# A change to a kernel

A Trainium2 kernel in raw Bass. Each change is traced through the code before it is run; then its result is given, and at the end why.

## The inputs

From the reference program:

~~~python
D_MODEL = 2048
BATCH = 1
SEQ = 256
DEPTH = 2
N_A = (DEPTH + 1) // 2
N_B = DEPTH - N_A
D_RNN = D_MODEL
LRU_BLOCK = 256
N_BLK = D_RNN // LRU_BLOCK
CONV_W = 4
LRU_C = 8.0
N_HEADS = D_MODEL // 128
NOPE_D = 128
ROPE_D = 64
QK_D = NOPE_D + ROPE_D
V_D = 128
Q_LORA = 512
KV_LORA = 512
ROPE_THETA = 10000.0
Q_BLOCK = 128
D_FF = ((8 * D_MODEL // 3 + 255) // 256) * 256
NORM_EPS = 1e-6
kernel_name = "yoco_rglru_mla_hybrid"
_drawn_inputs = setup_inputs
def setup_inputs(seed: int = 0) -> dict:
    key = jax.random.key(seed)
    ks = jax.random.split(key, 32)
    f32 = jnp.float32
    def w(k, shape, fan_in):
        return jax.random.normal(k, shape, f32) * (fan_in ** -0.5)
    def gain(k, shape):
        return 1.0 + 0.02 * jax.random.normal(k, shape, f32)
    def bias(k, shape):
        return 0.02 * jax.random.normal(k, shape, f32)
    x = jax.random.normal(ks[0], (BATCH, SEQ, D_MODEL), f32)
    offset = jax.random.randint(ks[1], (BATCH, 1), 0, 1024, dtype=jnp.int32)
    positions = offset + jnp.arange(SEQ, dtype=jnp.int32)[None, :]
    u = jax.random.uniform(ks[2], (N_A, D_RNN), f32, minval=0.9, maxval=0.999)
    a0 = u ** (1.0 / LRU_C)
    lru_lambda = jnp.log(a0) - jnp.log1p(-a0)
    return {
        "x": x,
        "positions": positions,
        "norm_mix": gain(ks[3], (DEPTH, D_MODEL)),
        "norm_ffn": gain(ks[4], (DEPTH, D_MODEL)),
        "lru_w_in": w(ks[5], (N_A, D_MODEL, 2 * D_RNN), D_MODEL),
        "lru_b_in": bias(ks[6], (N_A, 2 * D_RNN)),
        "lru_conv_w": w(ks[7], (N_A, CONV_W, D_RNN), CONV_W),
        "lru_conv_b": bias(ks[8], (N_A, D_RNN)),
        "lru_w_gate": w(ks[9], (N_A, N_BLK, LRU_BLOCK, 2 * LRU_BLOCK), LRU_BLOCK),
        "lru_b_gate": bias(ks[10], (N_A, N_BLK, 2 * LRU_BLOCK)),
        "lru_lambda": lru_lambda,
        "lru_w_out": w(ks[11], (N_A, D_RNN, D_MODEL), D_RNN),
        "lru_b_out": bias(ks[12], (N_A, D_MODEL)),
        "kv_norm_in": gain(ks[13], (D_MODEL,)),
        "w_dkv": w(ks[14], (D_MODEL, KV_LORA + ROPE_D), D_MODEL),
        "kv_latent_norm": gain(ks[15], (KV_LORA,)),
        "w_ukv": w(ks[16], (KV_LORA, N_HEADS, NOPE_D + V_D), KV_LORA),
        "k_norm": gain(ks[17], (QK_D,)),
        "w_dq": w(ks[18], (N_B, D_MODEL, Q_LORA), D_MODEL),
        "q_latent_norm": gain(ks[19], (N_B, Q_LORA)),
        "w_uq": w(ks[20], (N_B, Q_LORA, N_HEADS, QK_D), Q_LORA),
        "q_norm": gain(ks[21], (N_B, QK_D)),
        "w_o": w(ks[22], (N_B, N_HEADS * V_D, D_MODEL), N_HEADS * V_D),
        "ffn_w_in": w(ks[23], (DEPTH, D_MODEL, 2 * D_FF), D_MODEL),
        "ffn_w_out": w(ks[24], (DEPTH, D_FF, D_MODEL), D_FF),
    }
def setup_inputs(seed=0):
    import zlib
    import numpy as np
    out = dict(_drawn_inputs(seed))
    spreads = {}
    factors = {'norm_mix': 4.633,
     'norm_ffn': 2.833,
     'lru_b_gate': 8.0,
     'kv_norm_in': 8.0,
     'kv_latent_norm': 8.0,
     'k_norm': 8.0,
     'q_latent_norm': 8.0,
     'q_norm': 8.0,
     'lru_b_out': 2.974}
    for name, (base, spread) in spreads.items():
        noise = np.random.default_rng([zlib.crc32(name.encode()), seed]).standard_normal(out[name].shape)
        drawn = base * np.exp(spread * noise) if base else spread * noise
        out[name] = __import__('jax').numpy.asarray(drawn.astype(out[name].dtype))
    for name, factor in factors.items():
        out[name] = (out[name] * factor).astype(out[name].dtype)
    return out
~~~

## The kernel

This version passes the check below. Parts that the changes do not touch are left out, as marked.

~~~python
from contextlib import ExitStack
import numpy as np
import concourse.bass as bass
from concourse import mybir
F32 = mybir.dt.float32
F32R = mybir.dt.float32r
I32 = mybir.dt.int32
ALU = mybir.AluOpType
ACT = mybir.ActivationFunctionType
AX = mybir.AxisListType
P = 128
SEQ = 256
NT = SEQ // P
D = 2048
KT = D // P
FF = 5632
W = 512
KC = 4
FB = FF // W
NB = D // W
HEADS, NOPE, ROPE, QK, VD = 16, 128, 64, 192, 128
PAIRS = HEADS // 2
# ... lines 23 to 31 left out
C_GEL = C_GATE + 4
C_LOUT = C_GEL + 16
C_UP0 = C_LOUT + 16
C_DOWN0 = C_UP0 + 8 * FB
C_DKV = C_DOWN0 + 4 * FB
C_DQ = C_DKV + 8
C_PAIR = C_DQ + 4
C_WO = C_PAIR + 2 * PAIRS
C_UP1 = C_WO + 16
C_DOWN1 = C_UP1 + 8 * FB
CHUNKS = C_DOWN1 + 4 * FB
DOWN_C = (C_LOUT, C_DOWN0, C_WO, C_DOWN1)
DOWN_G = (4, 2 * FB, 4, 2 * FB)
DOWN_G0 = (0, 4, 4 + 2 * FB, 8 + 2 * FB)
HI0 = {"x": 0, "lru": 16, 0: 80, 1: 96, "mix": 112, 2: 128}
# ... lines 47 to 54 left out
LO_AT = (0, 10, 6, 14)
# ... lines 56 to 58 left out
PASS_UNITS = 2 * FB
DOWN_UNITS = 2 * PASS_UNITS
DOWN_SUMS = (2, 5, 8, 11, 14, 17)
UP_TILES, DOWN_TILES = (0, 1, 2, 3), (0, 2, 1, 3)
SUM_BLOCKS = S_BLOCKS + 2
SUMS = len(S_UNITS) * S_BLOCKS + 2 * len(DOWN_SUMS)
def act_slot(g):
    return 4 * g if g < 2 else 8 + 4 * (g % 2)
# ... lines 67 to 69 left out
def build_program(nc, a, out):
    x, positions = a["x"], a["positions"]
    ctx = ExitStack()
    with ctx:
        def sb(name, shape, dt=F32, stack=ctx):
            return stack.enter_context(nc.sbuf_tensor(name, shape, dt))
        def sem(name):
            return ctx.enter_context(nc.semaphore(name))
# ... lines 78 to 80 left out
        with nc.sbuf_tensor("raw", [P, 4, KC, W], F32) as raw_t:
            pass
        raw_lo_t = sb("raw_lo", [P, 4, KC, W], F32R)
        w_hi_t = sb("w_hi", [P, 4, KC, W], F32R)
        with nc.sbuf_tensor("t_raw", [P, LO_TILES, W], F32) as t_raw:
            pass
        w_lo_t = sb("w_lo", [P, LO_TILES, W], F32R)
        raw, raw_lo, w_hi = ([t[:, s, :, :] for s in range(4)] for t in (raw_t, raw_lo_t, w_hi_t))
        w_lo = [w_lo_t[:, LO_AT[s]:LO_AT[s] + KC, :] for s in range(4)]
# ... lines 90 to 104 left out
        with nc.sbuf_tensor("feat", [P, 4 * FB, SEQ], F32) as feat:
# ... lines 106 to 147 left out
        ps = [ctx.enter_context(nc.psum_tensor(f"bank{i}", [P, W], F32)) for i in range(8)]
        SS_X, SS_D, SS_T, RS = 0, 2, 10, 12
# ... lines 150 to 160 left out
        w_lo_done = sem("w_lo_done")
        chunk_used = sem("chunk_used")
# ... lines 163 to 176 left out
        bout_added = sem("bout_added")
        rstd_done = sem("rstd_done")
        ms_done = sem("ms_done")
        act_hi_done = sem("act_hi_done")
# ... lines 181 to 196 left out
        q_norm = sem("q_norm")
# ... lines 198 to 203 left out
        st_lo = sem("st_lo")
        h_done = sem("h_done")
        hT_mm = sem("hT_mm")
        hT_copied = sem("hT_copied")
        h_sq = sem("h_sq")
# ... lines 209 to 221 left out
        bank_done = sem("bank_done")
        h_shared = sem("h_shared")
        out_ready = sem("out_ready")
# ... lines 225 to 247 left out
        q_rs = sem("q_rs")
# ... lines 249 to 255 left out
        s_max = sem("s_max")
# ... lines 257 to 262 left out
        v_done = sem("v_done")
        o_mm = sem("o_mm")
        o_done = sem("o_done")
# ... lines 266 to 290 left out
        def _(sp_):
            for t in range(NT):
                sp_.dma_start(h[:, t, :], x[0, t * P:(t + 1) * P, :]).then_inc(x_in[t], 16)
            def load(m, s, src, dst=None, in_place=False):
                if not (isinstance(m, int) and m == 0):
                    sp_.wait_ge(chunk_used if in_place else w_lo_done, 4 * m + s - 3)
                sp_.dma_start(raw[s] if dst is None else dst, src).then_inc(raw_in[s], 16)
# ... lines 298 to 302 left out
            for dst, src in vec_loads[9:]:
                sp_.dma_start(dst, src, allow_slow_non_contiguous=True).then_inc(vec_bc_in, 16)
            with sp_.Fori(1, NB) as j:
                for s in range(4):
                    load(j + C_REC // 4, s, tile_rows(w_in, s * KC * P, j * W + D))
            gate_rows = a["lru_w_gate"][0].rearrange("n d e -> (n d) e")
            for s in range(4):
                load(C_GATE // 4, s, tile_rows(gate_rows, s * KC * P, 0))
# ... lines 311 to 322 stand in the diff
                    load(2 * i + ((c0 + u) // 4), u % 4, by_half[:, :, 2 * u:2 * u + 2, at],
                         raw[u % 4].rearrange("p (f k) n -> p f k n", f=2), in_place)
                for u in range(8):
                    unit(0, u, slice(0, W), u >= 4)
# ... lines 327 to 341 stand in the diff
                load((C_DKV + j) // 4, j % 4, src, dst.rearrange("p (k n) -> p k n", k=2), j < 4)
            for s in range(4):
                load(C_DQ // 4, s, tile_rows(a["w_dq"][0], s * KC * P, 0))
            w_ukv = a["w_ukv"].rearrange("c h d -> c (h d)")
            w_uq = a["w_uq"][0].rearrange("c h d -> c (h d)")
            with sp_.Fori(0, PAIRS // 2) as i:
                for u in range(2):
                    load(i + C_PAIR // 4, 2 * u, tile_rows(w_ukv, 0, i * (2 * W) + u * W))
# ... lines 350 to 358 stand in the diff
                sp_.dma_start(out_v[:, :, b * W:(b + 1) * W], h[:, :, b * W:(b + 1) * W]).then_inc(stored, 16)
            for b in range(2, NB):
                for t in range(NT):
                    sp_.wait_ge(out_ready, 2 * b + t - 3)
                    sp_.dma_start(out_v[:, t, b * W:(b + 1) * W], h[:, t, b * W:(b + 1) * W]).then_inc(stored, 16)
            sp_.wait_ge(stored, 16 * (2 + 2 * NT))
        def col(row_tile, c):
            return cols[:, row_tile, c:c + 1]
        def stat(c, n=1):
            return stats[:, c:c + n]
        gain = {"x": G_MIX0, 0: G_FFN0, 1: G_KV, "mix": G_MIX1, 2: G_FFN1}
        def hT_bank(kind, b, q):
            return ps[((4, 5), (6, 7), (0, 2), (1, 3))[b][q // 2] if kind == 1 else 2 * b + q // 2]
        def hT_psum(kind, b, q):
            return hT_bank(kind, b, q)[:, (q % 2) * SEQ:(q % 2 + 1) * SEQ]
        def xT_psum(b, q):
            return ps[4 + q][:, 0:SEQ]
        def lru_bank(idx, q):
            return ps[4 * (idx % 2) + q][:, 0:SEQ]
# ... lines 378 to 415 left out
        def down_sum_no(n):
            half, v = divmod(n, PASS_UNITS)
            return len(DOWN_SUMS) * half + DOWN_SUMS.index(v)
        def down_unit_no(f, n):
# ... lines 420 to 425 stand in the diff
            return w_lo_t[:, 6 * e + 3:6 * e + 6, :]
        @block.scalar
        def _(act):
            A = nc.scalar
            def split(m, s, of_pair=False):
                if isinstance(m, int) and 4 * m + s >= CHUNKS:
                    return
                size = chunk_size(4 * m + s if isinstance(m, int) else s + (C_PAIR if of_pair else 0))
                act.wait_ge(raw_in[s], 16 * m + 16)
                if not (isinstance(m, int) and m == 0):
                    act.wait_ge(chunk_used, 4 * m + s - 3)
                A.activation(flat_chunk(w_hi, s, size), flat_chunk(raw, s, size), ACT.Copy).then_inc(w_hi_done, 1)
            def act_tiles(kind, b):
                if kind != "x":
                    act.wait_ge(hT_mm, kind * NB + b + 1)
                for q in range(4):
                    k = 4 * b + q
                    if kind == "x":
                        act.wait_ge(xT_mm, k + 1)
                    A.activation(act_hi[:, k, :], xT_psum(b, q) if kind == "x" else hT_psum(kind, b, q), ACT.Copy,
                                 scale=col(0, gain[kind] + k)).then_inc(act_hi_done, 1)
                    if kind in (0, 2) and b and q == 1:
                        for n in range(2):
                            i = A.activation(side_a[:, b - 1, n, :], hT_psum(kind, b, n), ACT.Copy,
                                             scale=col(0, gain[kind] + 4 * b + n))
                        i.then_inc(side_copied, 1)
                    if kind == 1 and q % 2:
                        A.activation(feat[:, k - 1:k + 1, :].rearrange("p a b -> p (a b)"), hT_bank(1, b, q)[:, :],
                                     ACT.Copy).then_inc(hT_copied, 1)
            def squares(d, b):
                act.wait_ge(h_done, d * NB + b + 1)
                if d + b:
                    act.wait_ge(h_sq, d * NB + b)
                for t in range(NT):
                    i = A.activation(junk[:, t, :], h[:, t, b * W:(b + 1) * W], ACT.Square,
                                     accum_out=stat(SS_D + NB * t + b))
                i.then_inc(h_sq, 1)
            def stationary(d, g, slot):
                source_ready(act, d, g)
                if d in (1, 3):
                    act.wait_ge(chunk_used, DOWN_C[d] + (2 * g - 2 if g >= 4 else 2 * g - 6))
                elif d == 2:
                    act.wait_ge(chunk_used, DOWN_C[d] - (g == 0))
                else:
                    act.wait_ge(chunk_used, DOWN_C[d] - 3 + g)
                A.activation(act_hi[:, slot:slot + 4, :], feat[:, 4 * (g % FB):4 * (g % FB) + 4, :],
                             ACT.Copy).then_inc(st_hi, 1)
# ... lines 473 to 478 left out
            def split_sums(m, s, q, e, tiles=UP_TILES, g_no=None):
                b21, b12 = tiles[1], tiles[2]
                first = slice(0, b21 + 1, b21)
# ... lines 482 to 504 left out
            def two_pass(f):
                d = 2 * f + 1
                c0 = DOWN_C[d]
                def p1_out(n, half):
                    act.wait_ge(chunk_used, c0 + n + 1)
                    act.wait_ge(h_shared, 2 * f + half)
                    A.activation(gtmp[:, 0, :], banks_of(half == 0)[1][0][:, :], ACT.Copy).then_inc(p1_done, 1)
                for n in range(DOWN_UNITS - 4):
                    half, v = divmod(n, PASS_UNITS)
                    if n == 0:
                        gT_out(FB - 1, FB * (f + 1), ps[0:2])
                    if v == DOWN_SUMS[-1]:
                        p1_out(n, half)
                    if n % 2:
                        stationary(d, (n + 3) // 2, act_slot((n + 3) // 2))
                    if half == 1 and v == 1 and d < 3:
                        squares(d, 0)
# ... lines 522 to 548 stand in the diff
                def following(i, u):
                    i, u = i + u // 4, (u + 4) % 8
                    if isinstance(i, int) and i == FB:
# ... lines 552 to 556 left out
                def body(i, odd):
                    result, shared = banks_of(odd)
# ... lines 559 to 682 left out
            for s in range(16):
                n = C_GEL + s
                if s % 4 == 3:
                    j = s // 4
                    act.wait_ge(chunk_used, n + 1)
# ... lines 688 to 691 left out
                    for q in range(4):
                        A.activation(gi[:, q, :], lru_bank(12 + j, q), ACT.Gelu_apprx_tanh,
                                     bias=col(1, B_IN + 4 * j + q)).then_inc(act_hi_done, 1)
                if s == 12:
                    stationary(0, 0, act_slot(0))
                split((n + 4) // 4, s % 4)
                if s in (0, 1, 4, 5):
# ... lines 699 to 705 stand in the diff
                if j == 0:
                    act_tiles(1, 3)
                    act.wait_ge(hT_copied, 8)
                    act.wait_ge(act_lo_done, LO0[1] + 16)
                act.wait_ge(chunk_used, C_DKV + j + 1)
                for k in (2 * j, 2 * j + 1):
                    A.activation(act_hi[:, k, :], feat[:, k, :], ACT.Copy,
                                 scale=col(0, G_MIX1 + k)).then_inc(act_hi_done, 1)
                if j == 7:
                    act.wait_ge(rstd_done, 2)
                    act.wait_ge(act_lo_done, LO0["mix"] + 16)
                    for t in range(NT):
                        for hf in range(2):
                            A.activation(ckr[:, t, hf * HALF:(hf + 1) * HALF], ps[4 + 2 * hf + t][:, 0:HALF], ACT.Copy,
                                         scale=stat(RS + 4 + t)).then_inc(ckr_done, 1)
# ... lines 721 to 745 left out
            def pair(m, u, live=True, mid=True, old=True, first=False, last=False):
# ... lines 747 to 787 left out
                if old:
                    act.wait_ge(o_mm, p - 1)
                    A.activation(feat[:, bass.ds(2 * p - 4, 2), :], ps[7][:, :].rearrange("p (e s) -> p e s", e=2),
                                 ACT.Copy).then_inc(o_done, 1)
# ... lines 792 to 799 left out
            with act.Fori(1, PAIRS // 2 - 1) as m:
                pair(m, 0)
                pair(m, 1)
# ... lines 803 to 810 stand in the diff
        def _(dve):
            V = nc.vector
            def split(m, s, of_pair=False, to=w_lo):
                if isinstance(m, int) and 4 * m + s >= CHUNKS:
                    return
                size = chunk_size(4 * m + s if isinstance(m, int) else s + (C_PAIR if of_pair else 0))
                dve.wait_ge(w_hi_done, 4 * m + s + 1)
                V.tensor_tensor(flat_chunk(to, s, size), flat_chunk(raw, s, size),
                                flat_chunk(w_hi, s, size).bitcast(F32), ALU.subtract).then_inc(w_lo_done, 1)
# ... lines 820 to 822 left out
            def act_tiles(kind, b):
                for q in range(4):
                    k = 4 * b + q
                    if kind == "x":
                        dve.wait_ge(act_hi_done, k + 1)
                    elif q % 2 == 0:
                        dve.wait_ge(act_hi_done, HI0[kind] + k + 2)
                        if kind == 1:
                            dve.wait_ge(hT_copied, k // 2 + 1)
                        elif b and q == 0:
# ... lines 833 to 846 stand in the diff
                                act_hi[:, slot:slot + 4, :].bitcast(F32), ALU.subtract).then_inc(st_lo, 1)
            def sums(m, s, q, e, tiles=UP_TILES):
                b11, b21, b12, b22 = (raw[s][:, n, :] for n in tiles)
                dve.wait_ge(raw_in[s], 16 * m + 16)
                dve.wait_ge(chunk_used, 4 * m + s - 3)
                t13, t4 = sum_tiles(t_raw, e)[:, 0:2, :], sum_tiles(t_raw, e)[:, 2, :]
                V.tensor_tensor(t13[:, 0, :], b11, b12, ALU.add)
                V.tensor_tensor(t13[:, 1, :], b12, b22, ALU.add).then_inc(t_sum, 1)
                dve.wait_ge(t_sum, 3 * q + 1)
                V.tensor_tensor(b12, t13[:, 0, :], b22, ALU.add).then_inc(t_sum, 1)
                dve.wait_ge(t_sum, 3 * q + 2)
                V.tensor_tensor(t4, b12, b21, ALU.add).then_inc(t_sum, 1)
# ... lines 859 to 879 left out
            def down_sums(f, n):
# ... lines 881 to 893 left out
                V.tensor_tensor(s_raw[:, j, 3, :], a12, s_raw[:, j, 1, :], ALU.add).then_inc(g_sum, 1)
                sums(m, s, down_unit_no(f, n), g_no % 2, DOWN_TILES)
            def down_split(f, n):
# ... lines 897 to 899 left out
                elif down_sum(n):
# ... lines 901 to 903 left out
                    V.tensor_tensor(s_lo[:, j, :, :], s_raw[:, j, :, :], s_hi[:, j, :, :].bitcast(F32),
                                    ALU.subtract).then_inc(g_sum_lo, 1)
# ... lines 906 to 911 stand in the diff
                    n = 4 * f + 2 * half
                    shared_add(banks_of(half == 0)[1], SUM_BLOCKS * f + S_BLOCKS + half,
                               (FB + 2) * f + FB + half)
                    for t in range(NT):
                        hb = h[:, t, (2 * half) * W:(2 * half + 1) * W]
                        V.tensor_tensor(hb, hb, gtmp[:, t, :], ALU.add)
                    for t in range(NT):
# ... lines 919 to 939 stand in the diff
                        if half and d < 3:
                            dve.wait_ge(h_sq, NB * d + 2)
                        shared_to_h(half)
# ... lines 943 to 985 stand in the diff
                                                  in1=gtmp[:, t, :], op0=ALU.mult, op1=ALU.mult)
                def following(i, u):
# ... lines 988 to 997 left out
                def result_out(i, result):
                    dve.wait_ge(chunk_used, 8 * i + (c0 + 8))
# ... lines 1000 to 1009 left out
                def body(i, odd):
                    result, shared = banks_of(odd)
# ... lines 1012 to 1114 left out
            def convolve(j):
                for w in (3, 2, 1, 0):
                    for q in range(4):
                        k = 4 * j + q
                        tap = col(1, CONV_W + KT * w + k)
                        src, dst = utmp[:, q, w:w + SEQ], feat[:, k, :]
# ... lines 1121 to 1180 left out
            def scans(bt):
# ... lines 1182 to 1186 left out
                for k in range(8 * bt, 8 * bt + 8):
                    V.tensor_tensor_scan(feat[:, k, :], feat[:, 32 + k % 8, :], feat[:, 16 + k, :], 0.0,
                                         ALU.mult, ALU.add).then_inc(scan_done, 1)
            for s in range(16):
# ... lines 1191 to 1195 left out
                if s % 4 == 3:
                    j = s // 4
                    dve.wait_ge(act_hi_done, HI0["lru"] + 48 + 4 * (j + 1))
                    dve.wait_ge(scan_done, 4 * (j + 1))
                    y4 = feat[:, 4 * j:4 * j + 4, :]
                    V.tensor_tensor(y4, y4, gi[:, :, :], ALU.mult).then_inc(y_done, 1)
# ... lines 1202 to 1208 stand in the diff
                if j == 0:
                    act_tiles(1, 3)
                for k in (2 * j, 2 * j + 1):
                    dve.wait_ge(act_hi_done, HI0["mix"] + k + 1)
# ... lines 1213 to 1222 left out
            V.tensor_tensor(kr_all[:, :, :], kr_all[:, :, :], rot_k[:, :, :], ALU.add).then_inc(kr_step, 1)
# ... lines 1224 to 1249 left out
            def pair(m, u, live=True, mid=True, old=True, last=False):
# ... lines 1251 to 1304 left out
                if live:
# ... lines 1306 to 1317 left out
                    V.tensor_tensor(qr[:, :, :, :].rearrange("p t e d -> p (t e d)"),
                                    qr[:, :, :, :].rearrange("p t e d -> p (t e d)"),
                                    rot[:, :, :, :].rearrange("p t e d -> p (t e d)"), ALU.add).then_inc(q_norm, 1)
            pair(0, 0, mid=False, old=False)
            pair(0, 1, old=False)
            with dve.Fori(1, PAIRS // 2 - 1) as m:
                pair(m, 0)
                pair(m, 1)
# ... lines 1326 to 1333 stand in the diff
        def _(pool):
            G = nc.gpsimd
            n_pool = [0]
# ... lines 1337 to 1409 left out
        def _(pe):
            T = nc.tensor
            def products(outs, k, t_of, s, kk, c0, width, first, last):
                for t in range(NT):
                    hi, lo = (buf[:, k, t * P:(t + 1) * P] for buf in (act_hi, act_lo))
# ... lines 1415 to 1421 left out
            def chunk(m, s, outs, k0, first, last, width=W, rows_of=chunk_rows, between=None, at=2):
                pe.wait_ge(w_lo_done, 4 * m + s + 1)
                for kk in range(KC):
                    if kk == at and between:
                        between()
                    i = products(outs, k0 + kk, rows_of, s, kk, 0, width, first and kk == 0, last and kk == KC - 1)
                i.then_inc(chunk_used, 1)
            def transpose_h(d, b):
                pe.wait_ge(h_done, d * NB + b + 1)
                for q in range(4):
                    for t in range(NT):
                        k = 4 * b + q
# ... lines 1434 to 1466 stand in the diff
                    for t in range(NT):
                        i = T.transpose(banks[q // 2][:, (q % 2) * SEQ + t * P:(q % 2) * SEQ + (t + 1) * P],
                                        gtmp[:, t, q * P:(q + 1) * P], ident[:, :])
                i.then_inc(gT_mm, 1)
            def product(bank, x, w, first, last):
                for n, (x_part, w_part) in enumerate(((x[0], w[0]), (x[0], w[1]), (x[1], w[0]))):
                    i = T.matmul(bank[:, :], x_part, w_part, start=first and n == 0, stop=last and n == 2)
# ... lines 1474 to 1492 stand in the diff
                return i
            def sum_unit(s, e, j, k0, result, shared, first, last, gT_needed, tiles=UP_TILES):
                own = [tuple(buf[s][:, n, :] for buf in (w_hi, raw_lo)) for n in tiles]
# ... lines 1496 to 1507 left out
            def up(f, c0, d):
                def body(i, odd):
                    result, shared = banks_of(odd)
                    for u in range(8):
# ... lines 1512 to 1515 left out
                        pe.wait_ge(w_lo_done, 8 * i + (c0 + u + 1))
# ... lines 1517 to 1523 left out
                        else:
                            e = plain_unit(u % 4, 2 * u, result, u == 0, u == 7)
                        e.then_inc(chunk_used, 1)
                for u in range(8):
# ... lines 1528 to 1538 stand in the diff
                    half, v = divmod(n, PASS_UNITS)
                    result, shared = banks_of(half == 0)
                    s, k0 = n % 4, act_slot(n // 2) + 2 * (n % 2)
                    if v == 0:
                        pe.wait_ge(u_done, (FB + 2) * f + FB + half)
                    if n % 2 == 0:
                        pe.wait_ge(st_lo, DOWN_G0[d] + n // 2 + 1)
                    pe.wait_ge(w_lo_done, DOWN_C[d] + n + 1)
                    if down_sum(n):
                        g_no = down_sum_no(n)
                        pe.wait_ge(g_sum_lo, 2 * len(DOWN_SUMS) * f + g_no + 1)
                        if half and v == DOWN_SUMS[0]:
                            pe.wait_ge(h_done, NB * d + 2)
                        sum_unit(s, g_no % 2, g_no % 3, k0, result, shared, v == DOWN_SUMS[0], v == DOWN_SUMS[-1],
                                 FB * (f + 1), DOWN_TILES).then_inc(chunk_used, 1)
                    elif v == PASS_UNITS - 1:
                        last_unit(s, k0, result).then_inc(chunk_used, 1)
                    elif n == 1 or (half and d < 3 and v in (PASS_UNITS - 3, PASS_UNITS - 2)):
                        plain_unit(s, k0, result, False, False, (0,), DOWN_TILES)
                        if n == 1:
                            transpose_g(FB * (f + 1), shared[0:2])
                        else:
                            pe.wait_ge(u_done, (FB + 2) * (f + 1))
                            transpose_h(d, v - (PASS_UNITS - 3))
                        plain_unit(s, k0, result, False, False, (1,), DOWN_TILES).then_inc(chunk_used, 1)
                    else:
                        plain_unit(s, k0, result, v == 0, False, tiles=DOWN_TILES).then_inc(chunk_used, 1)
# ... lines 1566 to 1630 left out
            for j in range(1, NB):
                if j >= 2:
                    pe.wait_ge(act_hi_done, HI0["lru"] + 4 * (j - 1))
                in_block(j, j)
            for n in range(8):
                pe.wait_ge(act_hi_done, HI0["lru"] + 4 * (n + 3))
                pe.wait_ge(rec_lo, n + 1)
                pe.wait_ge(w_lo_done, C_GATE + n // 2 + 1)
                kks = (2 * (n % 2), 2 * (n % 2) + 1)
                i = lru_tiles(4 + n, n // 2, kks, lambda kk: (rec_split[:, n % 4, 0, kk % 2, :],
                                                              rec_split[:, n % 4, 1, kk % 2, :]), True, True)
                i.then_inc(chunk_used if n % 2 else gate_half, 1)
            with pe.Fori(0, NB // 2) as j2:
# ... lines 1644 to 1650 stand in the diff
                pe.wait_ge(act_lo_done, LO0[1] + max(8, 4 * (j // 2 + 1)))
                pe.wait_ge(w_lo_done, C_DKV + j + 1)
# ... lines 1653 to 1658 left out
                i.then_inc(chunk_used, 1)
# ... lines 1660 to 1698 left out
            def attend(p, u):
                pe.wait_ge(pt_act, p - 1)
                pe.wait_ge(pt_dve, p - 1)
                for e in range(2):
                    T.matmul(ps[7][:, e * SEQ:(e + 1) * SEQ], v_sb[:, u, 0, e, :], pT[:, e, 0:SEQ],
                             start=True, stop=False)
                    i = T.matmul(ps[7][:, e * SEQ + P:(e + 1) * SEQ], v_sb[:, u, 1, e, :], pT[:, e, SEQ:3 * P],
                                 start=False, stop=True)
                i.then_inc(o_mm, 1)
# ... lines 1708 to 1718 left out
            def pair(m, u, mid=True, old=True):
# ... lines 1720 to 1726 left out
                chunk(m + C_PAIR // 4, 2 * u, (ps[0][:, :], ps[1][:, :]), 0, True, True,
                      between=None if mid else lambda: transpose_latent(1, cq), at=3)
# ... lines 1729 to 1738 left out
            pair(0, 0, mid=False, old=False)
            pair(0, 1, old=False)
# ... lines 1741 to 1756 stand in the diff
         "lru_b_gate", "lru_lambda", "lru_w_out", "lru_b_out", "kv_norm_in", "w_dkv", "kv_latent_norm", "w_ukv",
         "k_norm", "w_dq", "q_latent_norm", "w_uq", "q_norm", "w_o", "ffn_w_in", "ffn_w_out"]
def kernel(**inputs):
# ... lines 1760 to 1770 left out
    result = run_bass_kernel_spmd(nc, [feeds], core_ids=[0])
    return result.results[0]["out"]
~~~

## The check

Each version is built for the chip and then run in the instruction-level simulator with its race detector on. The run must end, and the outputs must be finite and agree with the reference within bounds. A version can fail by a data race, a semaphore race, a deadlock, NaN or inf, wrong values, a read of memory that it has not written, or a refusal by the build. The simulator fills memory that was never written with NaN and refuses most reads of bytes that still belong to an earlier tile.

## Change 1, to the kernel above

~~~diff
--- before.py
+++ after.py
@@ -311,12 +311,6 @@
             with sp_.Fori(0, NB) as j:
                 for s in range(4):
                     load(j + C_GEL // 4, s, tile_rows(w_in, s * KC * P, j * W))
-            def down(w, c0, groups):
-                by_group = w.rearrange("(g k p) n -> p g k n", k=KC, p=P)
-                with sp_.Fori(0, groups) as g:
-                    for b in range(NB):
-                        src = by_group[:, bass.ds(g, 1), :, b * W:(b + 1) * W]
-                        load(g + c0 // 4, b, src.rearrange("p g k n -> p (g k) n"))
             def up(w, c0):
                 by_half = w.rearrange("(k p) (f n) -> p f k n", p=P, f=2)
                 def unit(i, u, at, in_place):
@@ -327,15 +321,15 @@
                 with sp_.Fori(1, FB) as i:
                     for u in range(8):
                         unit(i, u, bass.ds(i * W, W), True)
-            def two_pass(w, c0):
+            def two_pass(w, c0, units, in_place):
                 by_pass = w.rearrange("(k p) (h n) -> p h k n", p=P, h=2)
-                for n in range(DOWN_UNITS):
-                    half, v = divmod(n, PASS_UNITS)
+                for n in range(2 * units):
+                    half, v = divmod(n, units)
                     load((c0 + n) // 4, n % 4, by_pass[:, half, 2 * v:2 * v + 2, :],
-                         raw[n % 4].rearrange("p (k f) n -> p k (f n)", k=2), True)
-            down(a["lru_w_out"][0], C_LOUT, 4)
+                         raw[n % 4].rearrange("p (k f) n -> p k (f n)", k=2), in_place)
+            two_pass(a["lru_w_out"][0], C_LOUT, KT // 2, False)
             up(a["ffn_w_in"][0], C_UP0)
-            two_pass(a["ffn_w_out"][0], C_DOWN0)
+            two_pass(a["ffn_w_out"][0], C_DOWN0, PASS_UNITS, True)
             for j in range(8):
                 src = a["w_dkv"][2 * j * P:(2 * j + 2) * P, :].rearrange("(k p) n -> p k n", p=P)
                 dst = raw[j % 4].rearrange("p k n -> p (k n)")[:, 0:2 * DKV]
@@ -350,9 +344,9 @@
                     dst = raw[2 * u + 1].rearrange("p k n -> p (k n)")[:, 0:KC * 2 * QK]
                     load(i + C_PAIR // 4, 2 * u + 1, tile_rows(w_uq, 0, i * (4 * QK) + u * 2 * QK, 2 * QK),
                          dst.rearrange("p (k n) -> p k n", k=KC))
-            down(a["w_o"][0], C_WO, 4)
+            two_pass(a["w_o"][0], C_WO, KT // 2, False)
             up(a["ffn_w_in"][1], C_UP1)
-            two_pass(a["ffn_w_out"][1], C_DOWN1)
+            two_pass(a["ffn_w_out"][1], C_DOWN1, PASS_UNITS, True)
             out_v = out[0].rearrange("(t p) d -> p t d", p=P)
             for b in range(2):
                 sp_.wait_ge(h_done, 3 * NB + b + 1)
@@ -420,6 +414,9 @@
             return SUMS * f + 3 * S_BLOCKS + down_sum_no(n)
         def banks_of(odd):
             return (ps[4:8], ps[0:4]) if odd else (ps[0:4], ps[4:8])
+        def pass_banks(d, half):
+            banks = banks_of((half + d) % 2 == 1)[0]
+            return banks if d % 2 else [banks[n] for n in (0, 2, 1, 3)]
         def sum_tiles(t, e):
             return t[:, 6 * e:6 * e + 3, :]
         def sum_hi_tiles(e):
@@ -522,27 +519,25 @@
                         squares(d, 1)
                     down_split(f, n + 4)
                 if d < 3:
-                    for n in range(4):
-                        if n in (1, 2):
-                            act_tiles(d, n - 1)
-                        if n == 3:
-                            squares(d, 2)
-                            squares(d, 3)
-                            act_tiles(d, 2)
-                        split((c0 + DOWN_UNITS + n) // 4, n)
-            def down(d):
-                def group(g, slot_next, last=False):
-                    for b in range(NB):
-                        if b == 0 and not last:
-                            stationary(d, g + 1, slot_next)
-                        if last and d < 3:
-                            squares(d, b)
-                            if b >= 1:
-                                act_tiles(d, b - 1)
-                        split(g + (DOWN_C[d] // 4 + 1), b)
-                for g in range(DOWN_G[d] - 1):
-                    group(g, act_slot(g + 1))
-                group(DOWN_G[d] - 1, None, last=True)
+                    into_next(d, c0 + DOWN_UNITS)
+            def into_next(d, c_next):
+                for n in range(4):
+                    if n in (1, 2):
+                        act_tiles(d, n - 1)
+                    if n == 3:
+                        squares(d, 2)
+                        squares(d, 3)
+                        act_tiles(d, 2)
+                    split((c_next + n) // 4, n)
+            def project(d):
+                for n in range(KT - 4):
+                    if n in (1, 3) or n == d == 0:
+                        stationary(d, (n + 3) // 2, act_slot((n + 3) // 2))
+                    if n == KT // 2 + 1:
+                        squares(d, 0)
+                        squares(d, 1)
+                    split((DOWN_C[d] + n + 4) // 4, n % 4)
+                into_next(d, DOWN_C[d] + KT)
             def up(f, c0, d):
                 def silu(t, src):
                     return A.activation(gtmp[:, t, :], src, ACT.Silu, scale=stat(RS + 2 * (d + 1) + t))
@@ -699,7 +694,7 @@
                     decay_tiles({0: 0, 1: 4, 4: 8, 5: 12}[s])
                 if s in (2, 6):
                     sqrt_batch(s // 4)
-            down(0)
+            project(0)
             up(0, C_UP0, 0)
             two_pass(0)
             for j in range(8):
@@ -803,8 +798,9 @@
             pair(PAIRS // 2 - 1, 0)
             pair(PAIRS // 2 - 1, 1, last=True)
             pair(PAIRS // 2, 0, live=False)
+            stationary(2, 1, act_slot(1))
             pair(PAIRS // 2, 1, live=False, mid=False)
-            down(2)
+            project(2)
             up(1, C_UP1, 2)
             two_pass(1)
         @block.vector
@@ -833,14 +829,6 @@
                             dve.wait_ge(side_copied, 3 * (kind // 2) + b)
                     lo_tile(k, xT_psum(b, q) if kind == "x" else hT_psum(kind, b, q),
                             col(0, gain[kind] + k)).then_inc(act_lo_done, 1)
-            def update(d, b):
-                dve.wait_ge(chunk_used, DOWN_C[d] + 4 * (DOWN_G[d] - 1) + b + 1)
-                if d == 0 and b == 0:
-                    dve.wait_ge(bout_added, 1)
-                for t in range(NT):
-                    hb = h[:, t, b * W:(b + 1) * W]
-                    i = V.tensor_tensor(hb, hb, ps[2 * b + t][:, :], ALU.add)
-                i.then_inc(h_done, 1)
             def stationary(g, slot, n):
                 dve.wait_ge(st_hi, n)
                 V.tensor_tensor(act_lo[:, slot:slot + 4, :], feat[:, 4 * (g % FB):4 * (g % FB) + 4, :],
@@ -906,6 +894,46 @@
                     split_sums(m, s, down_unit_no(f, n), g_no % 2)
                 else:
                     split(m, s, to=raw_lo)
+            def results_to_h(d, half, units):
+                result = pass_banks(d, half)
+                if d % 2:
+                    dve.wait_ge(h_shared, d + half)
+                elif d == 0 and half == 0:
+                    dve.wait_ge(bout_added, 1)
+                for b in (0, 1):
+                    for t in range(NT):
+                        if b + t < 2:
+                            dve.wait_ge(bank_done, 6 * d + 3 * half + 2 * b + t + 1)
+                        else:
+                            dve.wait_ge(chunk_used, DOWN_C[d] + units * (half + 1))
+                        hb = h[:, t, (2 * half + b) * W:(2 * half + b + 1) * W]
+                        i = V.tensor_tensor(hb, hb, result[2 * t + b][:, :], ALU.add)
+                        if d == 3 and half:
+                            i.then_inc(out_ready, 1)
+                        elif t:
+                            i.then_inc(h_done, 1)
+            def into_next(d, c_next, units):
+                for n in range(4):
+                    if n in (1, 2):
+                        act_tiles(d, n - 1)
+                    if n == 2:
+                        results_to_h(d, 1, units)
+                    if n == 3:
+                        dve.wait_ge(h_sq, NB * (d + 1))
+                        if d:
+                            dve.wait_ge(rstd_done, d)
+                        V.tensor_reduce(stat(SS_T, 2), stat(SS_D, NT * NB).rearrange("p (t b) -> p t b", t=NT),
+                                        AX.X, ALU.add).then_inc(ms_done, 1)
+                        act_tiles(d, 2)
+                    split((c_next + n) // 4, n, to=w_lo if d == 1 else raw_lo)
+            def project(d):
+                for n in range(KT - 4):
+                    if n in (1, 3) or n == d == 0:
+                        stationary((n + 3) // 2, act_slot((n + 3) // 2), DOWN_G0[d] + (n + 3) // 2 + 1)
+                    if n == KT // 2 - 1:
+                        results_to_h(d, 0, KT // 2)
+                    split((DOWN_C[d] + n + 4) // 4, n % 4)
+                into_next(d, DOWN_C[d] + KT, KT // 2)
             def two_pass(f):
                 d = 2 * f + 1
                 def shared_to_h(half):
@@ -919,21 +947,6 @@
                         hb = h[:, t, (2 * half + 1) * W:(2 * half + 2) * W]
                         i = V.tensor_tensor(hb, hb, mix[:, t, :], ALU.subtract)
                     i.then_inc(h_shared, 1)
-                def results_to_h(half):
-                    result = banks_of(half == 0)[0]
-                    dve.wait_ge(h_shared, 2 * f + half + 1)
-                    for b in (0, 1):
-                        for t in range(NT):
-                            if b + t < 2:
-                                dve.wait_ge(bank_done, 6 * f + 3 * half + 2 * b + t + 1)
-                            else:
-                                dve.wait_ge(chunk_used, DOWN_C[d] + PASS_UNITS * (half + 1))
-                            hb = h[:, t, (2 * half + b) * W:(2 * half + b + 1) * W]
-                            i = V.tensor_tensor(hb, hb, result[2 * t + b][:, :], ALU.add)
-                            if d == 3 and half:
-                                i.then_inc(out_ready, 1)
-                            elif t:
-                                i.then_inc(h_done, 1)
                 for n in range(DOWN_UNITS - 4):
                     half, v = divmod(n, PASS_UNITS)
                     if v == DOWN_SUMS[-1]:
@@ -943,43 +956,14 @@
                     if n % 2:
                         stationary((n + 3) // 2, act_slot((n + 3) // 2), DOWN_G0[d] + (n + 3) // 2 + 1)
                     if n == PASS_UNITS - 1:
-                        results_to_h(0)
+                        results_to_h(d, 0, PASS_UNITS)
                     if n + 4 < DOWN_UNITS and down_sum(n + 4):
                         down_sums(f, n + 4)
                     down_split(f, n + 4)
                 if d == 3:
-                    results_to_h(1)
-                    return
-                for n in range(4):
-                    if n in (1, 2):
-                        act_tiles(d, n - 1)
-                    if n == 2:
-                        results_to_h(1)
-                    if n == 3:
-                        dve.wait_ge(h_sq, NB * (d + 1))
-                        dve.wait_ge(rstd_done, d)
-                        V.tensor_reduce(stat(SS_T, 2), stat(SS_D, NT * NB).rearrange("p (t b) -> p t b", t=NT),
-                                        AX.X, ALU.add).then_inc(ms_done, 1)
-                        act_tiles(d, 2)
-                    split((DOWN_C[d] + DOWN_UNITS + n) // 4, n)
-            def down(d):
-                def group(g, slot_next, last=False):
-                    for b in range(NB):
-                        if b == 0 and not last:
-                            stationary(g + 1, slot_next, g + (DOWN_G0[d] + 2))
-                        if last:
-                            update(d, b)
-                            if d < 3 and b >= 1:
-                                act_tiles(d, b - 1)
-                        split(g + (DOWN_C[d] // 4 + 1), b, to=raw_lo if last and d in (0, 2) else w_lo)
-                for g in range(DOWN_G[d] - 1):
-                    group(g, act_slot(g + 1))
-                group(DOWN_G[d] - 1, None, last=True)
-                dve.wait_ge(h_sq, NB * (d + 1))
-                if d:
-                    dve.wait_ge(rstd_done, d)
-                V.tensor_reduce(stat(SS_T, 2), stat(SS_D, NT * NB).rearrange("p (t b) -> p t b", t=NT),
-                                AX.X, ALU.add).then_inc(ms_done, 1)
+                    results_to_h(d, 1, PASS_UNITS)
+                else:
+                    into_next(d, DOWN_C[d] + DOWN_UNITS, PASS_UNITS)
             def up(f, c0, d):
                 def gated(t, src):
                     return V.scalar_tensor_tensor(out=gtmp[:, t, :], in0=src, scalar=stat(RS + 2 * (d + 1) + t),
@@ -1202,7 +1186,7 @@
                 if s == 12:
                     stationary(0, act_slot(0), 1)
                 split((n + 4) // 4, s % 4)
-            down(0)
+            project(0)
             up(0, C_UP0, 0)
             two_pass(0)
             for j in range(8):
@@ -1326,8 +1310,9 @@
             pair(PAIRS // 2 - 1, 0)
             pair(PAIRS // 2 - 1, 1, last=True)
             pair(PAIRS // 2, 0, live=False)
+            stationary(1, act_slot(1), DOWN_G0[2] + 2)
             pair(PAIRS // 2, 1, live=False, mid=False)
-            down(2)
+            project(2)
             up(1, C_UP1, 2)
             two_pass(1)
         @block.gpsimd
@@ -1434,33 +1419,6 @@
                         i = T.transpose(hT_psum(d, b, q)[:, t * P:(t + 1) * P], h[:, t, k * P:(k + 1) * P],
                                         ident[:, :])
                 i.then_inc(hT_mm, 1)
-            def down_block(d, g, slot, b, first=False, last=False, between=None):
-                if b == 0:
-                    pe.wait_ge(st_lo, g + (DOWN_G0[d] + 1))
-                if first:
-                    if d == 0:
-                        pe.wait_ge(act_hi_done, HI0[0] - 4 * (b < 2))
-                    elif d == 2 and b == 0:
-                        pe.wait_ge(v_done, PAIRS)
-                    elif d == 2 and b == 1:
-                        pe.wait_ge(q_norm, PAIRS)
-                    elif d == 2 and b == 2:
-                        pe.wait_ge(s_max, 2 * PAIRS)
-                    elif d == 2 and b == 3:
-                        pe.wait_ge(o_done, PAIRS)
-                chunk(g + DOWN_C[d] // 4, b, (ps[2 * b][:, :], ps[2 * b + 1][:, :]), slot, first, last,
-                      between=between)
-                if last and b >= 1:
-                    transpose_h(d, b - 1)
-            def down(d):
-                def group(g, slot, first=False, last=False):
-                    for b in range(NB):
-                        down_block(d, g, slot, b, first, last)
-                if d == 0:
-                    group(0, act_slot(0), first=True)
-                for g in range(1, DOWN_G[d] - 1):
-                    group(g, act_slot(g))
-                group(DOWN_G[d] - 1, act_slot(DOWN_G[d] - 1), last=True)
             def transpose_g(n, banks):
                 pe.wait_ge(g_done, n)
                 for q in range(4):
@@ -1474,19 +1432,19 @@
                 return i
             def x_tile(k, t):
                 return tuple(buf[:, k, t * P:(t + 1) * P] for buf in (act_hi, act_lo))
-            def plain_unit(s, k0, result, first, last, ks=(0, 1), tiles=UP_TILES):
+            def plain_unit(s, k0, result, first, last, ks=(0, 1), tiles=UP_TILES, lo=raw_lo, halves=(0, 1)):
                 for kk in ks:
                     for t in range(NT):
-                        for half in range(2):
-                            w = tuple(buf[s][:, tiles[2 * half + kk], :] for buf in (w_hi, raw_lo))
+                        for half in halves:
+                            w = tuple(buf[s][:, tiles[2 * half + kk], :] for buf in (w_hi, lo))
                             i = product(result[2 * t + half], x_tile(k0 + kk, t), w, first and kk == 0,
                                         last and kk == 1)
                 return i
-            def last_unit(s, k0, result):
+            def last_unit(s, k0, result, lo=raw_lo):
                 for half in range(2):
                     for t in range(NT):
                         for kk in range(2):
-                            w = tuple(buf[s][:, DOWN_TILES[2 * half + kk], :] for buf in (w_hi, raw_lo))
+                            w = tuple(buf[s][:, DOWN_TILES[2 * half + kk], :] for buf in (w_hi, lo))
                             i = product(result[2 * t + half], x_tile(k0 + kk, t), w, False, kk == 1)
                         if half + t < 2:
                             i.then_inc(bank_done, 1)
@@ -1528,11 +1486,44 @@
                     pe.wait_ge(act_lo_done, LO0[d] + max(8, 2 * u + 2))
                     pe.wait_ge(w_lo_done, c0 + u + 1)
                     plain_unit(u % 4, 2 * u, ps[0:4], u == 0, u == 7).then_inc(chunk_used, 1)
-                    if u == 1:
-                        transpose_h(d, 3)
+                    if u < 2:
+                        transpose_h(d, 2 + u)
                 with pe.Fori(0, S_BLOCKS // 2) as j:
                     body(2 * j + 1, True)
                     body(2 * j + 2, False)
+            def half_units(d, half):
+                for n in range(2):
+                    if half == 0:
+                        pe.wait_ge(w_lo_done, DOWN_C[d] + n + 1)
+                    i = plain_unit(n, 2 * n, pass_banks(d, 0), n == 0, False, tiles=DOWN_TILES, lo=w_lo, halves=(half,))
+                    if half:
+                        i.then_inc(chunk_used, 1)
+            def projection_unit(d, n, between=None):
+                half, v = divmod(n, KT // 2)
+                s, result = n % 4, pass_banks(d, half)
+                if v % 2 == 0 and half == 0:
+                    pe.wait_ge(st_lo, DOWN_G0[d] + v // 2 + 1)
+                if d == 0 and v == 0:
+                    pe.wait_ge(act_hi_done, HI0[0] - 4 * (1 - half))
+                elif d == 2 and n == KT // 2:
+                    pe.wait_ge(s_max, 2 * PAIRS)
+                    pe.wait_ge(o_done, PAIRS)
+                pe.wait_ge(w_lo_done, DOWN_C[d] + n + 1)
+                if v == KT // 2 - 1:
+                    i = last_unit(s, 2 * v, result, w_lo)
+                elif between or half and v in (5, 6):
+                    plain_unit(s, 2 * v, result, False, False, (0,), DOWN_TILES, w_lo)
+                    if between:
+                        between()
+                    else:
+                        transpose_h(d, v - 5)
+                    i = plain_unit(s, 2 * v, result, False, False, (1,), DOWN_TILES, w_lo)
+                else:
+                    i = plain_unit(s, 2 * v, result, v == 0, False, tiles=DOWN_TILES, lo=w_lo)
+                i.then_inc(chunk_used, 1)
+            def project(d, n0=0):
+                for n in range(n0, KT):
+                    projection_unit(d, n)
             def two_pass(f):
                 d = 2 * f + 1
                 for n in range(DOWN_UNITS):
@@ -1644,7 +1635,7 @@
                 for u in range(2):
                     pe.wait_ge(act_hi_done, 8 * j2 + (HI0["lru"] + 4 * (11 + u)))
                     in_block(u, 2 * j2 + (C_GEL // 4 + u))
-            down(0)
+            project(0)
             up(0, C_UP0, 0)
             two_pass(0)
             for j in range(8):
@@ -1741,16 +1732,18 @@
             with pe.Fori(1, PAIRS // 2) as m:
                 pair(m, 0)
                 pair(m, 1)
-            down_block(2, 0, act_slot(0), 0, first=True)
+            pe.wait_ge(st_lo, DOWN_G0[2] + 1)
+            pe.wait_ge(v_done, PAIRS)
+            half_units(2, 0)
             transpose_heads(PAIRS, True)
             transpose_probs(PAIRS)
             scores(PAIRS)
             attend(PAIRS, 0)
-            down_block(2, 0, act_slot(0), 1, first=True)
+            pe.wait_ge(q_norm, PAIRS)
+            half_units(2, 1)
             transpose_probs(PAIRS + 1, mid=False)
-            down_block(2, 0, act_slot(0), 2, first=True, between=lambda: attend(PAIRS + 1, 1))
-            down_block(2, 0, act_slot(0), 3, first=True)
-            down(2)
+            projection_unit(2, 2, between=lambda: attend(PAIRS + 1, 1))
+            project(2, 3)
             up(1, C_UP1, 2)
             two_pass(1)
 NAMES = ["x", "positions", "norm_mix", "norm_ffn", "lru_w_in", "lru_b_in", "lru_conv_w", "lru_conv_b", "lru_w_gate",
~~~

### Trace

1. Hunks in order.
 - SP: `down` loader removed. `two_pass` takes `units` and `in_place`, and the w_out and w_o chunks now arrive as 2 k-tiles x 2 column blocks per raw slot.
 - Helper: `pass_banks(d, half)` over `ps`.
 - ACT: `into_next`, `project`, and an early `stationary(2, 1, ...)`. They touch act_hi, w_hi, `junk` and `stats`.
 - DVE: `update` and `down` removed. `results_to_h` generalised with `bank_done` at 6*d; `into_next`, `project` and an early stationary added.
 - PE: `down_block` and `down` removed. `plain_unit` gains `lo` and `halves` and `last_unit` gains `lo`; `half_units` and `projection_unit` added; `transpose_h(d, 2)` moves into `up`.
 - PE attention tail: `half_units` around the last attention steps.

2. Constants. FB=11. The bases are C_GEL 20, C_LOUT 36, C_UP0 52, C_DOWN0 140, C_DKV 184, C_PAIR 196, C_WO 212, C_UP1 228. DOWN_G0 is (0, 4, 26, 30). A projection still has 16 chunks, so all later counts stay.

3. Load layout. Is the tile order right? The destination `"p (k f) n -> p k (f n)", k=2` puts (k, f) in tile 2k+f. PE reads `DOWN_TILES[2*half+kk]` with (0,2,1,3): half 0 reads tiles 0,2 and half 1 reads 1,3. These match. The source index 2v runs to 14 of 16 k-tiles. With `in_place=False` the load of chunk c waits `w_lo_done` c-3, meaning chunk c-4 was split out of raw. The projection reads w_hi and w_lo only (`lo=w_lo`), so raw is free.

4. Splits. `project` splits C+4 to C+15 and `into_next` four more. The first four up chunks go to raw_lo for d=0 and 2, as `up`'s `plain_unit` reads; d=1 goes to w_lo for DKV. ACT waits `chunk_used` c-3 before w_hi, and DVE follows through `w_hi_done`, which also protects w_lo.

5. Stationary. ACT for d=0: n=0 gives g=1, n=1 gives g=2, n=3 gives g=3; slots are 4, 8, 12. The waits 34, 35, 36 cover the last gelu chunks reading those slots. DVE waits `st_hi` 2, 3, 4. PE waits `st_lo` v//2+1 at v=0,2,4,6, that is 1 to 4. For d=2 the base is 26: g=1 waits 28, g=2 29, g=3 30, and d=3 starts after 30. Units read slot 2v, which equals the g slots. `source_ready` is left out; g=1 needs heads 4 to 7, whose feat tiles `pair` writes at p=4 and 5, before this point in ACT's order.

6. Banks. For d=0 and 2, half 0 has `banks_of(False)[0]` = ps0..3 permuted to (0,2,1,3), and half 1 ps4..7 likewise. So `result[2*t+b]` is ps[2b+t] in the first half and ps[4+2b+t] in the second. For d=1 and 3, half 0 is ps4..7 unpermuted, equal to the removed `banks_of(half == 0)[0]`.

7. Do projection writes meet old readers? At d=0 unit 0, `act_hi_done` 76 covers gelu j=2 on ps0..3. Unit 8 waits 80, covering j=3 on ps4..7. At d=2, `v_done` precedes ps0,1 and `q_norm` precedes ps2,3. Unit 8 waits `s_max` 16 and `o_done` 8 before ps4..7. The probability copies are awaited by `attend(9)`, earlier on PE. All old guards survive.

8. `bank_done`. `last_unit` increments at (half,t) = (0,0), (0,1), (1,0), 3 per pass and 6 per d. DVE waits 6d+3half+2b+t+1: for d=0 values 1,2,3 then 4,5,6; for d=1 from 7; for d=3 half 1 up to 24. The fourth bank uses `chunk_used` DOWN_C+8 or +16 for a projection and +22 or +44 for the ffn. `h_shared` d+half equals the old 2f+half+1. `h_done` rises once per b, 4 per d, as before.

9. Transposes. Unit 13 (v=5) runs `transpose_h(d,0)` into ps0,1 after `h_done` 4d+1, the add that read ps0 then ps1. Unit 14 writes ps2,3 after 4d+2. `transpose_h(d,2)` and (d,3) write ps4,5 and ps6,7 after 4d+3 and 4d+4. The permutation makes each `h_done` cover precisely its bank pair. The Trainium skill says a transpose clears its own bank's bits; half 1 accumulates in other banks.

10. Does ACT overwrite act_hi under PE? `act_tiles(d,0)` writes slots 0..3 after `hT_mm` 4d+1, raised inside v=5, when units 8 and 9 are past; the skill says MATMULs complete in program order. `act_tiles(d,1)` writes 4..7 after v=6; units 10 and 11 are past. `act_tiles(d,2)` follows a transpose issued after the whole projection.

11. Deadlock at mid-projection. DVE at n=7 waits for unit 7; units 8 to 10 are already split. It then raises `h_done` for ACT's squares at n=9. ACT's splits up to C+12 come before that wait. No cycle.

12. Deadlock at the hand-over. PE unit 0 of `up` needs `act_lo_done` +8 and one split, and DVE supplies both by n=2 before anything needs `transpose_h(d,2)`. DVE n=2 then adds the second half, raising `h_done` 4d+4. ACT n=3 squares, then `act_tiles(d,2)` waits `hT_mm` 4d+3, raised after up unit 0. Unit 3's split comes at DVE n=3, and PE issues transposes 2 and 3 before it needs that split. It closes.

13. Statistics. DVE's reduce waits `h_sq` 4(d+1), and `rstd_done` d when d>0. Squares (d,0) overwrite `SS_D` only after an `h_done` raised later on DVE than the previous reduce.

14. Attention tail. `half_units(2,0)` waits `st_lo` 27, `v_done`, `w_lo_done` 213 and 214, and writes ps0,1 with start at k=0. No `chunk_used` rises until half 1; does anyone need 213 meanwhile? ACT's `stationary(2,1)` needs 212, reached by the last pair chunk. The first visible wait for 213 is the split of chunk 216 in `project(2)`, after both last pairs. `half_units(2,1)` raises 213 and 214. Unit 2 needs `st_lo` 28, issued on ACT and DVE before `pair(4,1)`, and w_lo 215 from DVE's `pair(4,0)`; then `attend(9)` runs to ps7, freeing that pair. Bodies of `pair` are partly left out; the printed lines give no cycle. Slots 4..7 are free of chunk readers at 212.

15. t_raw shares w_lo. The first sum unit waits `chunk_used` at least 57, past all projection reads up to 52.

16. Weighing. The riskiest new accesses are the transposes into ps0..3 during half 1 and the act_hi rewrites beside them. `h_done` 4d+b+1 with the permuted `pass_banks`, and `hT_mm` inside units 13 and 14, close them. The remaining doubt is in hidden `pair` lines around the early stationary. The forecast is a pass.

Verdict before the run: it passes the check (chance of passing: 84 in 100).

### Result

The version passed the check. It also gave the right result on a Trainium2 chip.

## Why change 1 passed

A near version failed with a data race:

~~~text
PsumBankConflict: PSUM bank conflict (core 0): PE WRITE(bank2) and the earlier DVE READ(bank2) both use PSUM bank 2, partitions 0-31, and nothing orders them: the earlier instruction is DVE instruction #1137 and engine PE is only synchronized with DVE instructions through #1127.
Prior Instruction I-4937 : DVE TensorTensor wait:S[q_rs]>=8 out=[dt.float32@qn_set:[[768, 128], [1, 384]]] in=[dt.float32@bank2_set:[[512, 128], [1, 384]], dt.float32@stats_set+42:[[80, 128], [1, 2], [0, 192]]] op=AluOpType.mult 
[cut]
~~~

From that version to this one (the hunks that bear on the fault; 4 others are left out):

~~~diff
--- before.py
+++ after.py
@@ -415,4 +415,7 @@
         def banks_of(odd):
             return (ps[4:8], ps[0:4]) if odd else (ps[0:4], ps[4:8])
+        def pass_banks(d, half):
+            banks = banks_of((half + d) % 2 == 1)[0]
+            return banks if d % 2 else [banks[n] for n in (0, 2, 1, 3)]
         def sum_tiles(t, e):
             return t[:, 6 * e:6 * e + 3, :]
@@ -796,4 +799,5 @@
             pair(PAIRS // 2 - 1, 1, last=True)
             pair(PAIRS // 2, 0, live=False)
+            stationary(2, 1, act_slot(1))
             pair(PAIRS // 2, 1, live=False, mid=False)
             project(2)
@@ -892,5 +896,5 @@
                     split(m, s, to=raw_lo)
             def results_to_h(d, half, units):
-                result = banks_of((half + d) % 2 == 1)[0]
+                result = pass_banks(d, half)
                 if d % 2:
                     dve.wait_ge(h_shared, d + half)
@@ -1307,4 +1311,5 @@
             pair(PAIRS // 2 - 1, 1, last=True)
             pair(PAIRS // 2, 0, live=False)
+            stationary(1, act_slot(1), DOWN_G0[2] + 2)
             pair(PAIRS // 2, 1, live=False, mid=False)
             project(2)
@@ -1491,10 +1496,10 @@
                     if half == 0:
                         pe.wait_ge(w_lo_done, DOWN_C[d] + n + 1)
-                    i = plain_unit(n, 2 * n, ps[0:4], n == 0, False, tiles=DOWN_TILES, lo=w_lo, halves=(half,))
+                    i = plain_unit(n, 2 * n, pass_banks(d, 0), n == 0, False, tiles=DOWN_TILES, lo=w_lo, halves=(half,))
                     if half:
                         i.then_inc(chunk_used, 1)
             def projection_unit(d, n, between=None):
                 half, v = divmod(n, KT // 2)
-                s, result = n % 4, banks_of(half == 1)[0]
+                s, result = n % 4, pass_banks(d, half)
                 if v % 2 == 0 and half == 0:
                     pe.wait_ge(st_lo, DOWN_G0[d] + v // 2 + 1)
~~~

The easiest place to break is the attention tail, where `half_units(2, 0)` starts the output projection while q normalisation may still read PSUM. Of the two guards `v_done` and `q_norm`, PE has passed only `v_done` by then, besides its waits for operands (`st_lo`, `w_lo_done`); `pe.wait_ge(q_norm, PAIRS)` comes before `half_units(2, 1)`. So the first half may write only banks 0 and 1.

`plain_unit` writes `result[2 * t + half]`. `pass_banks(2, 0)` orders the banks 0, 2, 1, 3, so half 0 hits banks 0 and 1, and half 1 hits 2 and 3 after `q_norm`. `results_to_h` reads through the same list, so values stay matched.

The near version passed `ps[0:4]`: half 0 then wrote banks 0 and 2. Its message shows a PE write of bank2 unordered with a DVE `TensorTensor` that waits `S[q_rs]>=8` and reads bank2. The PE instruction is not named; it is likely the first half unit. The rule is the message's and the Trainium skill's PSUM page: two engines on one bank and quadrant must be ordered.

The near version also lacked the early `stationary(2, 1, act_slot(1))`. Unit 2 waits for `st_lo` 28 before `attend(PAIRS + 1, 1)`, while ACT's last pair waits `o_mm` 8, which that attend raises. Read from the code, that is a cycle; not run, since the conflict came first.

The trace in hindsight. The forecast was right. Step 7 decided it ("`v_done` precedes ps0,1 and `q_norm` precedes ps2,3"), resting on the permutation in step 6.

Step 8 is false in "4 per d": for d=3 the second half raises `out_ready`, so `h_done` rises only 2.

Step 9 is false in "a transpose clears its own bank's bits" as the skill's words: the page says that of 1- or 2-byte elements, and `h` takes float32 `x`. The separate banks close that step anyway.

Step 14 rested on left-out `pair` lines for w_lo 215 and the early stationary; step 5 on left-out `source_ready`. The pass settles those doubts for the simulator, and the separate chip run gave the right result.

To carry over. When an accumulation is split so that part starts before all old readers of its banks finish, list the physical banks each part writes through the index expression, and match them to the waits already passed at that point.
